# A change to a kernel

A Trainium2 kernel in raw Bass for eight cores. Each change is traced through the code before it is run; then its result is given, and at the end why.

## The inputs

From the reference program:

~~~python
D_MODEL = 1024
BATCH = 8
SEQ = 2048
DEPTH = 4
N_MIXERS = 3
N_A_LAYERS = (DEPTH + 2) // 3
N_B_LAYERS = (DEPTH + 1) // 3
N_C_LAYERS = DEPTH // 3
A_CHUNK = 128
A_GROUPS = 8
A_WIDTH = 3 * D_MODEL
A_GROUP_DIM = A_WIDTH // A_GROUPS
B_WIDTH = D_MODEL
B_WINDOWS = (2, 4, 8, 16)
B_GROUPS = len(B_WINDOWS)
B_GROUP_DIM = B_WIDTH // B_GROUPS
C_WIDTH = D_MODEL
C_KERNEL = 31
MLP_HIDDEN = 4 * D_MODEL
EPS = 1e-6
kernel_name = "interleaved_gmlp_pool_conformer_trunk"
def setup_inputs(seed: int = 0) -> dict:
    key = jax.random.key(seed)
    ks = iter(jax.random.split(key, 32))
    def nrm(shape, scale):
        return jax.random.normal(next(ks), shape, jnp.float32) * scale
    def gain(shape, noise=0.05):
        return 1.0 + nrm(shape, noise)
    na, nb, nc = N_A_LAYERS, N_B_LAYERS, N_C_LAYERS
    return {
        "x": nrm((BATCH, SEQ, D_MODEL), 1.0),
        "norm_mix": gain((DEPTH, D_MODEL)),
        "norm_mlp": gain((DEPTH, D_MODEL)),
        "norm_final": gain((D_MODEL,)),
        "a_w_in": nrm((na, D_MODEL, 2 * A_WIDTH), D_MODEL ** -0.5),
        "a_b_in": nrm((na, 2 * A_WIDTH), 0.01),
        "a_vn_g": gain((na, A_WIDTH)),
        "a_vn_b": nrm((na, A_WIDTH), 0.01),
        "a_w_s": nrm((na, A_GROUPS, A_CHUNK, A_CHUNK), A_CHUNK ** -0.5),
        "a_b_s": gain((na, A_GROUPS, A_CHUNK), 0.1),
        "a_w_out": nrm((na, A_WIDTH, D_MODEL), A_WIDTH ** -0.5),
        "b_w_in": nrm((nb, D_MODEL, B_WIDTH), D_MODEL ** -0.5),
        "b_w_grp": nrm((nb, B_GROUPS, B_GROUP_DIM, B_GROUP_DIM), B_GROUP_DIM ** -0.5),
        "b_b_grp": nrm((nb, B_GROUPS, B_GROUP_DIM), 0.01),
        "b_scale": gain((nb, B_WIDTH), 0.1),
        "b_w_out": nrm((nb, B_WIDTH, D_MODEL), B_WIDTH ** -0.5),
        "c_w_in": nrm((nc, D_MODEL, 2 * C_WIDTH), D_MODEL ** -0.5),
        "c_w_dw": nrm((nc, C_KERNEL, C_WIDTH), C_KERNEL ** -0.5),
        "c_b_dw": nrm((nc, C_WIDTH), 0.01),
        "c_ln_g": gain((nc, C_WIDTH)),
        "c_ln_b": nrm((nc, C_WIDTH), 0.01),
        "c_w_out": nrm((nc, C_WIDTH, D_MODEL), C_WIDTH ** -0.5),
        "m_w1": nrm((DEPTH, D_MODEL, MLP_HIDDEN), D_MODEL ** -0.5),
        "m_w2": nrm((DEPTH, MLP_HIDDEN, D_MODEL), MLP_HIDDEN ** -0.5),
    }
~~~

## The kernel

This version passes the check below. Parts that the changes do not touch are left out, as marked.

~~~python
import numpy as np
from contextlib import ExitStack
import concourse.bass as bass
import concourse.mybir as mybir
from concourse.bass_utils import run_bass_kernel_spmd
F32 = mybir.dt.float32
BF16 = mybir.dt.bfloat16
AF = mybir.ActivationFunctionType
ALU = mybir.AluOpType
D = 1024
KC = 8
AW = 3072
ACJ = 24
HID = 4096
EPS = 1e-6
# ... lines 16 to 22 stand in the diff
    n = 0
    def add(name, ncols):
        nonlocal n
        cols[name] = n
        n += ncols
# ... lines 28 to 30 left out
    add("norm_final", 8)
    for ia in range(2):
        add(f"a_bu{ia}", ACJ)
        add(f"a_vng{ia}", ACJ)
# ... lines 35 to 41 stand in the diff
    return cols, n
PCOLS, NPCOL = _pvec_layout()
def _cols(v):
    v = np.asarray(v, dtype=np.float32).reshape(-1, 128)
    return np.ascontiguousarray(v.T)
def build_pvec(inp):
    pv = np.zeros((128, NPCOL), dtype=np.float32)
# ... lines 49 to 54 left out
    put("norm_final", inp["norm_final"])
    for ia in range(2):
        put(f"a_bu{ia}", inp["a_b_in"][ia][:AW])
        put(f"a_vng{ia}", inp["a_vn_g"][ia])
# ... lines 59 to 70 stand in the diff
        self.at = {}
        self.count = {}
        self.silent = True
    def start(self, silent):
        self.silent = silent
        self.count = {}
    def up(self, sem, *keys, by=1):
        n = self.count.get(sem, 0) + by
        self.count[sem] = n
        for key in keys:
            if self.silent and key in self.at:
                raise ValueError(f"marked twice: {key}")
            self.at[key] = (sem, n)
        return self.sems[sem], by
# ... lines 85 to 92 left out
    def wait_ge(self, key):
        if key is None or self.marks.silent:
            return
        sem, n = self.marks.at[key]
        if self.seen.get(sem, 0) < n:
            self.seen[sem] = n
            self.e.wait_ge(self.marks.sems[sem], n)
class Ring:
    def __init__(self, n):
        self.n = n
# ... lines 103 to 113 stand in the diff
NT = 4
S = 512 * NT
PHASES = ("a0", "m0", "b1", "m1", "c2", "m2", "a3", "m3")
def xv(l, fb=None):
    return 9 * l + (1 if fb is None else 2 + fb)
def build_program():
    nc = bass.Bass("TRN2", target_bir_lowering=False)
    es = ExitStack()
    dram = {}
    def din(name, shape):
        dram[name] = nc.dram_tensor(name, list(shape), F32, kind="ExternalInput").ap()
# ... lines 125 to 129 left out
    din("a_b_s", (2, 8 * 128))
    din("a_w_out", (2, AW, D))
    din("b_w_in", (1, D, D))
    din("b_w_grp", (1, 4, 256, 256))
# ... lines 134 to 139 stand in the diff
    def sb(name, shape, dt, stack=es):
        return stack.enter_context(nc.sbuf_tensor(name, list(shape), dt))
# ... lines 142 to 148 stand in the diff
    sems = {n: es.enter_context(nc.semaphore(n)) for n in sem_names}
    mark = Marks(sems)
    up = mark.up
    xT = sb("xT", (128, KC, S), F32)
    pv = sb("pv", (128, NPCOL), F32)
    ident = sb("ident", (128, 128), F32)
# ... lines 155 to 157 left out
    onesm = sb("onesm", (128, 128), BF16)
    epst = sb("epst", (128, 1), F32)
    ring = [sb(f"ring{i}", (128, SLOT_ELEMS), BF16) for i in range(NSLOT)]
    sqb = [sb(f"rsq{i}", (128, 512), BF16) for i in range(NSQ)]
    sdb = [sb(f"rsd{i}", (128, 512), F32) for i in range(2)]
# ... lines 163 to 169 stand in the diff
    with ExitStack() as ph:
        a_S = sb("a_S", (128, ACJ, 128), F32, ph)
        a_wmb = sb("a_wmb", (128, 8, 128), BF16, ph)
        a_brow = sb("a_brow", (128, AW), BF16, ph)
# ... lines 174 to 185 left out
    with ExitStack() as ph:
        b_pext = [sb(f"b_pext{i}", (128, KC, 528), F32, ph) for i in range(2)]
        b_tA = sb("b_tA", (128, KC, 528), F32, ph)
        b_tB = sb("b_tB", (128, 6, 528), F32, ph)
# ... lines 190 to 206 stand in the diff
    def slot(r, use):
        return r.of.get(use, 0) if mark.silent else r.of[use]
    def bank(use):
        return banks[slot(bank_ring, use)]
    def w_slot(use, a):
        s = ring[slot(w_ring, use)]
        return s[:].rearrange("p (a b) -> p a b", a=a)
    def before(l, mlp):
# ... lines 215 to 222 stand in the diff
    def pe_stat(pe, k):
        bk = pe_take(pe, ("stat", k))
        for kc in range(KC):
            pe.wait_ge(("sq", k, kc))
            keys = [("sq_taken", k, kc)] + ([("stat", k)] if kc == 7 else [])
            pe.e.matmul(bk[:], lhsT=onesm[:], rhs=sqb[slot(sq_ring, (k, kc))][:], start=(kc == 0), stop=(kc == 7)).then_inc(*up("stat_mm", *keys))
    def pe_mlp(pe, l):
        def w1(i):
            fb, tt = divmod(i, NT)
            if fb == 0:
                pe_stat(pe, ("m", l, tt))
            for fc in range(4):
                bk = pe_take(pe, ("w1", l, i, fc))
                pe.wait_ge(("w", "w1", l, fb))
# ... lines 237 to 243 stand in the diff
        def w2(i):
            fb, tt = divmod(i, NT)
            for dc in range(KC):
                bk = pe_take(pe, ("w2", l, i, dc))
# ... lines 248 to 250 left out
                for fc in range(4):
                    mm = pe.e.matmul(bk[:], lhsT=w[:, fc, dc * 128:(dc + 1) * 128], rhs=m_aT[i % 2][:, fc, :],
                                     start=(fc == 0), stop=(fc == 3))
                keys = [("w2", l, i, dc)] + ([("w_used", ("w2", l, fb))] if tt == 3 and dc == 7 else [])
                mm.then_inc(*up("banks", *keys))
# ... lines 256 to 259 left out
            if i > 28:
                pe_after(pe, l, i - 29)
            w2(i)
        pe_after(pe, l, 3)
# ... lines 264 to 273 stand in the diff
                if tt == 0 and vp == 2:
                    for half in range(2):
                        bk = pe_take(pe, ("tr", l, half))
                        pe.wait_ge(("consts",))
# ... lines 278 to 280 left out
                        tr.then_inc(*up("banks", ("tr", l, half)))
                if tt == 0 and vp == 4:
                    for half in range(2):
                        bk = pe_take(pe, ("rs", l, half))
                        pe.wait_ge(("wmf", l, 1))
                        pe.e.matmul(bk[:], lhsT=onesf[:], rhs=a_wmf[:, half * 4:half * 4 + 4, :], start=True, stop=True).then_inc(
                            *up("banks", ("rs", l, half)))
                for c in range(4):
                    bk = pe_take(pe, ("v", l, tt, vp, c))
# ... lines 290 to 296 left out
                    keys = [("v", l, tt, vp, c)] + ([("w_used", ("wv", l, tt, vp))] if c == 3 else [])
# ... lines 298 to 332 left out
        for tt in range(NT):
# ... lines 334 to 345 left out
    def pe_mixer_b(pe, l):
        def p_part(tt):
            for dc in range(KC):
# ... lines 349 to 352 left out
                for kc in range(KC):
                    mm = pe.e.matmul(bk[:], lhsT=w[:, kc, dc % 4 * 128:(dc % 4 + 1) * 128], rhs=hTp[tt % 2][:, kc, :], start=(kc == 0), stop=(kc == 7))
                keys = [("p", tt, dc)] + ([("w_used", ("bi", tt, dc // 4))] if dc % 4 == 3 else [])
                mm.then_inc(*up("banks", *keys))
        def o_part(tt):
            wg = w_slot(("bg", tt), 16)
            for g in range(4):
                for ec in range(2):
                    bk = pe_take(pe, ("g", tt, g, ec))
                    pe.wait_ge(("w", "bg", tt))
                    pe.wait_ge(("pooled", tt, g))
                    for kk in range(2):
                        mm = pe.e.matmul(bk[:], lhsT=wg[:, g * 2 + kk, ec * 128:(ec + 1) * 128], rhs=b_pooled[:, 2 * g + kk, :], start=(kk == 0), stop=(kk == 1))
                    keys = [("g", tt, g, ec)] + ([("w_used", ("bg", tt))] if (g, ec) == (3, 1) else [])
                    mm.then_inc(*up("banks", *keys))
            for dc in range(KC):
                bk = pe_take(pe, ("bo", tt, dc))
# ... lines 370 to 372 left out
                for kc in range(KC):
                    mm = pe.e.matmul(bk[:], lhsT=w[:, kc, dc % 4 * 128:(dc % 4 + 1) * 128], rhs=b_pooled[:, kc, :], start=(kc == 0), stop=(kc == 7))
                keys = [("bo", tt, dc)] + ([("w_used", ("bo", tt, dc // 4))] if dc % 4 == 3 else [])
                mm.then_inc(*up("banks", *keys))
        p_part(0)
        for tt in range(NT):
            if tt + 1 < NT:
                p_part(tt + 1)
# ... lines 381 to 435 stand in the diff
        for l in range(4):
            (pe_mixer_a, pe_mixer_b, pe_mixer_c)[l % 3](pe, l)
            pe_mlp(pe, l)
    def act_root(act, k, tt, v, dst, free):
        for kc in range(KC):
            i, old = sq_ring.take((k, kc))
            if old is not None:
                act.wait_ge(("sq_taken", *old))
            act.wait_ge(("x", kc, tt, v))
            act.e.activation(out=sqb[i][:], in_=xs(kc, tt), func=AF.Square).then_inc(*up("squares", ("sq", k, kc)))
        act.wait_ge(("stat", k))
        act.wait_ge(free)
        act.e.activation(out=dst, in_=bank(("stat", k))[:], func=AF.Sqrt, bias=epst[:, 0:1], scale=1.0).then_inc(
            *up("inv_root", ("root", k), ("drained", ("stat", k))))
    def act_norm(act, k, tt, v):
        i, old = sd_ring.take(k)
        act_root(act, k, tt, v, sdb[i][:], ("sd_used", old) if old is not None else None)
# ... lines 453 to 459 stand in the diff
            fb, tt = divmod(i, NT)
            if fb == 0:
                act_root(act, ("m", l, tt), tt, xv(l), m_rstd[:, tt, :], before(l, True))
            for fc in range(4):
                act.wait_ge(("rl", l, i, fc))
                act.wait_ge(("w2", l, i - 2, 7) if i > 1 else before(l, True))
                act.e.activation(out=m_aT[i % 2][:, fc, :], in_=m_rl[fc % 2][:], func=AF.Square).then_inc(*up("hidden", ("aT", l, i, fc)))
# ... lines 467 to 508 left out
        for tt in range(NT):
# ... lines 510 to 516 left out
    def act_mixer_b(act, l):
        bs = PCOLS["b_scale"]
        def p_part(tt):
            for dc in range(KC):
                act.wait_ge(("p", tt, dc))
                act.wait_ge(("halo", tt))
                act.wait_ge(before(l, False))
                act.e.activation(out=b_pext[tt % 2][:, dc, 16:528], in_=bank(("p", tt, dc))[:], func=AF.Copy).then_inc(
                    *up("p", ("pext", tt, dc), ("drained", ("p", tt, dc))))
        def o_part(tt):
            for g in range(4):
                for ec in range(2):
# ... lines 529 to 531 left out
                    act.e.activation(out=b_pooled[:, oc, :], in_=bank(("g", tt, g, ec))[:], func=AF.Identity, bias=b_bsp[:, oc:oc + 1],
                                     scale=pv[:, bs + oc:bs + oc + 1]).then_inc(*up("grp", ("y2", tt, oc), ("drained", ("g", tt, g, ec))))
        p_part(0)
        for tt in range(NT):
            if tt + 1 < NT:
                p_part(tt + 1)
            if tt + 2 < NT:
                act_norm(act, ("n", l, tt + 2), tt + 2, xv(l - 1, 7))
# ... lines 540 to 590 stand in the diff
        for l in range(4):
            (act_mixer_a, act_mixer_b, act_mixer_c)[l % 3](act, l)
            act_mlp(act, l)
    def dve_norm(dve, k, l, tt, v, dst, free):
        sd = sdb[slot(sd_ring, k)]
        g = PCOLS[f"norm_mix{l}"]
        dve.wait_ge(("root", k))
        dve.e.reciprocal(out=sd[:], in_=sd[:]).then_inc(*up("inv", ("inv", k)))
        dve.wait_ge(("inv", k))
        dve.wait_ge(("pv",))
        dve.wait_ge(free)
        for kc in range(KC):
            dve.wait_ge(("x", kc, tt, v))
            keys = [("h", l, tt, kc)] + ([("sd_used", k)] if kc == 7 else [])
            dve.e.scalar_tensor_tensor(out=dst[:, kc, :], in0=xs(kc, tt), scalar=pv[:, g + kc:g + kc + 1], in1=sd[:], op0=ALU.mult, op1=ALU.mult).then_inc(
                *up("h", *keys))
    def dve_add(dve, use, dc, tt, v):
        dve.wait_ge(use)
        dve.wait_ge(("x", dc, tt, v - 1))
        dve.e.tensor_tensor(out=xs(dc, tt), in0=bank(use)[:], in1=xs(dc, tt), op=ALU.add).then_inc(
# ... lines 611 to 618 stand in the diff
        g = PCOLS["norm_final"]
        dve.wait_ge(("root", k))
        dve.e.reciprocal(out=sd[:], in_=sd[:]).then_inc(*up("inv", ("inv", k)))
        dve.wait_ge(("inv", k))
        for kc in range(KC):
            dve.wait_ge(("x", kc, tt, xv(3, 7)))
            keys = [("y", kc, tt)] + ([("sd_used", k)] if kc == 7 else [])
            dve.e.scalar_tensor_tensor(out=xs(kc, tt), in0=xs(kc, tt), scalar=pv[:, g + kc:g + kc + 1], in1=sd[:], op0=ALU.mult, op1=ALU.mult).then_inc(
                *up("scaled", *keys))
    def dve_mlp(dve, l):
        g = PCOLS[f"norm_mlp{l}"]
        def w1(i):
            fb, tt = divmod(i, NT)
            if fb == 0:
# ... lines 633 to 639 stand in the diff
            for fc in range(4):
                dve.wait_ge(("w1", l, i, fc))
                dve.wait_ge(("inv", ("m", l, tt)))
                dve.wait_ge(("aT", l, i, fc - 2) if fc > 1 else ("aT", l, i - 1, fc + 2) if i else before(l, True))
                dve.e.scalar_tensor_tensor(out=m_rl[fc % 2][:], in0=bank(("w1", l, i, fc))[:], scalar=0.0, in1=m_rstd[:, tt, :], op0=ALU.max, op1=ALU.mult).then_inc(
                    *up("relu", ("rl", l, i, fc), ("drained", ("w1", l, i, fc))))
# ... lines 646 to 676 left out
                        dve.e.scalar_tensor_tensor(out=a_S[:, cj, :], in0=bank(("rs", l, g // 4))[:, g % 4 * 128:(g % 4 + 1) * 128],
                                                   scalar=pv[:, vb + cj:vb + cj + 1], in1=a_bsb[:, g, :], op0=ALU.mult, op1=ALU.add).then_inc(
                            *up("gain_bias", *keys))
# ... lines 680 to 702 left out
        v0 = 0 if l == 0 else xv(l - 1, 7)
# ... lines 704 to 709 left out
        for tt in range(NT):
# ... lines 711 to 719 left out
    def dve_mixer_b(dve, l):
        bg, bs = PCOLS["b_bgrp"], PCOLS["b_scale"]
        v0 = xv(l - 1, 7)
# ... lines 723 to 727 left out
                dve.e.tensor_copy(out=b_pext[tt % 2][:, :, 0:16], in_=b_pext[(tt - 1) % 2][:, :, 512:528]).then_inc(*up("halo", ("halo", tt)))
        def sums(tt):
# ... lines 730 to 741 left out
            for g, src in enumerate((b_tA[:, 0:2, :], b_tB[:, 0:2, :], b_tA[:, 4:6, :], b_tB[:, 4:6, :])):
                wn = B_WINDOWS[g]
                dve.e.scalar_tensor_tensor(out=b_pooled[:, 2 * g:2 * g + 2, :], in0=src[:, :, 16:W], scalar=1.0 / wn, in1=p[:, 2 * g:2 * g + 2, 16:W],
                                           op0=ALU.mult, op1=ALU.subtract).then_inc(*up("pooled", ("pooled" if tt else "pooled_", tt, g)))
                if tt == 0:
# ... lines 747 to 749 left out
                    dve.e.tensor_tensor(out=b_fx[:, :, 0:n], in0=src[:, :, 16:16 + n], in1=invc[:, 0:n].unsqueeze(1).broadcast_to([128, 2, n]), op=ALU.mult).then_inc(
# ... lines 751 to 753 left out
                    dve.e.tensor_tensor(out=b_pooled[:, 2 * g:2 * g + 2, 0:n], in0=b_fx[:, :, 0:n], in1=p[:, 2 * g:2 * g + 2, 16:16 + n], op=ALU.subtract).then_inc(
                        *up("pooled", ("pooled", 0, g), ("fixed", g)))
        dve.wait_ge(before(l, False))
        dve.e.tensor_tensor(out=b_bsp[:], in0=pv[:, bg:bg + 8], in1=pv[:, bs:bs + 8], op=ALU.mult).then_inc(*up("bsp", ("bsp",)))
        halo(0)
        for tt in range(NT):
            sums(tt)
            if tt + 1 < NT:
                halo(tt + 1)
            if tt + 2 < NT:
                dve_norm(dve, ("n", l, tt + 2), l, tt + 2, v0, hTp[tt % 2], ("p", tt, 7))
# ... lines 765 to 840 stand in the diff
            (dve_mixer_a, dve_mixer_b, dve_mixer_c)[l % 3](dve, l)
            dve_mlp(dve, l)
    def load(pool, use, src, shape):
        a, b = shape
        i, old = w_ring.take(use)
        if old is not None:
            pool.wait_ge(("w_used", old))
        if a * b == SLOT_ELEMS:
            dst = ring[i][:].rearrange("p (a b) -> p a b", a=a)
        else:
            dst = ring[i][:, 0:a * b].rearrange("p (a b) -> p a b", a=a)
        pool.e.dma_start(out=dst, in_=src, max_dma_last_dim=8192).then_inc(*up("w_in%d" % i, ("w", *use), by=16))
    def rows(w, lo, hi):
        return w[:, lo:hi].rearrange("(kc p) f -> p kc f", p=128)
# ... lines 855 to 873 left out
        for tt in range(NT):
# ... lines 875 to 881 left out
    def pool_mixer_b(pool, l):
# ... lines 883 to 886 left out
        for tt in range(NT):
            if tt + 1 < NT:
                p_part(tt + 1)
            load(pool, ("bg", tt), dram["b_w_grp"][0].rearrange("g (kk p) e -> p (g kk) e", p=128), (8, 256))
# ... lines 891 to 906 stand in the diff
        pool.e.memset(onesm[:], 1.0 / D).then_inc(*up("consts"))
        pool.e.memset(epst[:], EPS).then_inc(*up("consts"))
        pool.wait_ge(("onesf",))
        pool.e.affine_select(out=ident[:], in_=onesf[:], pattern=[[1, 128]], compare_op=ALU.is_equal, fill=0.0, base=0, channel_multiplier=-1).then_inc(
# ... lines 911 to 918 left out
    def sp_program(e):
        sp = Engine(e, mark)
        def load_x(tt, after):
            sp.wait_ge(after)
            for h in range(2):
                sp.e.dma_start(out=xT[:, h * 4:h * 4 + 4, tt * 512:(tt + 1) * 512],
                               in_=dram["x"][h * 512:(h + 1) * 512, tt * 512:(tt + 1) * 512].rearrange("(kc p) s -> p kc s", p=128)).then_inc(
# ... lines 926 to 939 left out
        for tt in range(NT):
# ... lines 941 to 944 left out
        for tt in range(NT):
# ... lines 946 to 964 left out
WEIGHTS = ("a_w_in", "a_b_in", "a_w_s", "a_w_out", "b_w_in", "b_w_grp", "b_w_out", "c_w_in", "c_w_out", "m_w1", "m_w2")
def kernel(**inputs):
    x = np.asarray(inputs["x"], dtype=np.float32)
# ... lines 968 to 973 stand in the diff
    return np.stack([np.ascontiguousarray(np.asarray(r["out"], dtype=np.float32).T) for r in res.results], axis=0)
~~~

## The check

Each version is built for the chip and then run in the instruction-level simulator with its race detector on. The run must end, and the outputs must be finite and agree with the reference within bounds. A version can fail by a data race, a semaphore race, a deadlock, NaN or inf, wrong values, a read of memory that it has not written, or a refusal by the build. The simulator fills memory that was never written with NaN and refuses most reads of bytes that still belong to an earlier tile.

## Change 1, to the kernel above

~~~diff
--- before.py
+++ after.py
@@ -16,7 +16,7 @@
 B_WINDOWS = (2, 4, 8, 16)
 CK = 31
 NSLOT = 5
-NSQ = 6
+NSQ = 5
 SLOT_ELEMS = 4096
 def _pvec_layout():
     cols = {}
@@ -35,7 +35,6 @@
         add(f"a_vnb{ia}", ACJ)
     add("b_bgrp", 8)
     add("b_scale", 8)
-    add("c_wdw", CK * 8)
     add("c_bdw", 8)
     add("c_lng", 8)
     add("c_lnb", 8)
@@ -59,12 +58,21 @@
         put(f"a_vnb{ia}", inp["a_vn_b"][ia])
     put("b_bgrp", np.asarray(inp["b_b_grp"][0]).reshape(-1))
     put("b_scale", inp["b_scale"][0])
-    wdw = np.asarray(inp["c_w_dw"][0], dtype=np.float32).reshape(CK, 8, 128)
-    pv[:, PCOLS["c_wdw"]:PCOLS["c_wdw"] + CK * 8] = wdw.transpose(2, 1, 0).reshape(128, 8 * CK)
     put("c_bdw", inp["c_b_dw"][0])
     put("c_lng", inp["c_ln_g"][0])
     put("c_lnb", inp["c_ln_b"][0])
     return pv
+def build_toep(w_dw):
+    w = np.asarray(w_dw, dtype=np.float32).reshape(CK, 8, 4, 32)
+    out = np.zeros((4, 32, 8, 2, 32, 32), dtype=np.float32)
+    for t in range(32):
+        for to in range(32):
+            k0, k1 = CK - 1 - to + t, t - to - 2
+            if 0 <= k0 < CK:
+                out[:, t, :, 0, :, to] = w[k0].transpose(1, 0, 2)
+            if 0 <= k1 < CK:
+                out[:, t, :, 1, :, to] = w[k1].transpose(1, 0, 2)
+    return np.ascontiguousarray(out.reshape(128, 8, 2 * 32 * 32))
 class Marks:
     def __init__(self, sems):
         self.sems = sems
@@ -103,11 +111,12 @@
         self.of = {}
         self.restart()
     def restart(self):
-        self.i = 0
+        self.order = list(range(self.n))
         self.held = [None] * self.n
-    def take(self, use):
-        slot = self.i % self.n
-        self.i += 1
+    def take(self, use, among=None):
+        slot = next(s for s in self.order if among is None or s in among)
+        self.order.remove(slot)
+        self.order.append(slot)
         old, self.held[slot] = self.held[slot], use
         self.of[use] = slot
         return slot, old
@@ -134,6 +143,7 @@
     din("b_w_out", (1, D, D))
     din("c_w_in", (1, D, 2 * D))
     din("c_w_out", (1, D, D))
+    din("toep", (128, 8, 2048))
     din("m_w1", (4, D, HID))
     din("m_w2", (4, HID, D))
     out_d = nc.dram_tensor("out", [D, S], F32, kind="ExternalOutput").ap()
@@ -142,7 +152,7 @@
     sem_names = ["x_in%d" % i for i in range(8)] + ["pv_in", "consts", "invc", "banks", "stat_mm", "squares", "inv_root",
                  "inv", "h", "mh", "relu", "hidden", "x_sum", "sel", "brow", "masked", "wmb", "gain_bias", "gelu_v", "v_stat",
                  "aggr", "v_root", "v_inv", "v_norm", "gelu_u", "gate", "gated", "bsp", "halo", "p", "sums", "pooled", "grp",
-                 "identb", "taps", "sig", "glu", "conv", "conv_sq", "mean", "var", "cinv", "cent", "z", "scaled"]
+                 "sig", "glu", "yT", "clear", "spread", "spread_p", "toep0", "toep1", "conv", "conv2", "acc", "mean", "var", "cinv", "cent", "z", "scaled"]
     sem_names += ["w_in%d" % i for i in range(NSLOT)]
     sem_names += ["%s%d" % (n, i) for i in range(2) for n in ("ws_in", "bs_in", "bv_in")]
     sem_names += ["out%d" % i for i in range(16)]
@@ -163,7 +173,7 @@
     hTp = [sb(f"hTp{i}", (128, KC, 512), BF16) for i in range(2)]
     banks = [es.enter_context(nc.psum_tensor(f"bank{i}", [128, 512], F32)) for i in range(8)]
     with ExitStack() as ph:
-        m_hT = sb("m_hT", (128, KC, S), BF16, ph)
+        h_all = hTp + [sb(f"m_hT{i}", (128, KC, 512), BF16, ph) for i in (2, 3)]
         m_aT = [sb(f"m_aT{i}", (128, 4, 512), BF16, ph) for i in range(2)]
         m_rl = [sb(f"m_rl{i}", (128, 512), F32, ph) for i in range(2)]
         m_rstd = sb("m_rstd", (128, NT, 512), F32, ph)
@@ -190,17 +200,17 @@
         b_pooled = sb("b_pooled", (128, KC, 512), BF16, ph)
         b_bsp = sb("b_bsp", (128, 8), F32, ph)
         b_fx = sb("b_fx", (128, 2, 16), F32, ph)
-    CW = 544
     with ExitStack() as ph:
-        c_identb = sb("c_identb", (128, 128), BF16, ph)
-        c_yext = sb("c_yext", (128, KC, CW), BF16, ph)
-        c_dg = [sb(f"c_dg{i}", (128, CK, 128), BF16, ph) for i in range(2)]
-        c_acc = [sb(f"c_acc{i}", (128, KC, 512), F32, ph) for i in range(2)]
-        c_msq = sb("c_msq", (128, 512), F32, ph)
+        c_reg = sb("c_reg", (128, 32768), BF16, ph)
+        c_y = sb("c_y", (128, 2, 512), BF16, ph)
         c_sg = [sb(f"c_sg{i}", (128, 512), F32, ph) for i in range(2)]
-        c_mean = sb("c_mean", (128, 512), F32, ph)
-        c_rstd = sb("c_rstd", (128, 512), F32, ph)
-        c_nr = [sb(f"c_nr{i}", (128, 512), F32, ph) for i in range(2)]
+        c_rs1 = sb("c_rs1", (128, 512), F32, ph)
+    c_yT = [c_reg[:, 16384 + dc * 2048:16384 + (dc + 1) * 2048].rearrange("p (b c) -> p b c", c=32) for dc in range(KC)]
+    c_acc = [c_reg[:, dc * 4096:(dc + 1) * 4096].bitcast(F32) for dc in range(KC)]
+    c_rs = [c_y[:].rearrange("p a b -> p (a b)").bitcast(F32), c_rs1[:]]
+    c_mean = [sdb[0], sdb[1]]
+    c_nr = c_sg
+    c_cT = [h[:].rearrange("p a b -> p (a b)").bitcast(F32) for h in hTp]
     bank_ring, w_ring, sq_ring, sd_ring = Ring(8), Ring(NSLOT), Ring(NSQ), Ring(2)
     def xs(kc, tt):
         return xT[:, kc, tt * 512:(tt + 1) * 512]
@@ -215,8 +225,8 @@
         if mlp:
             return ("x", 7, 3, xv(l))
         return ("x", 7, 3, xv(l - 1, 7)) if l else None
-    def pe_take(pe, use):
-        i, old = bank_ring.take(use)
+    def pe_take(pe, use, among=None):
+        i, old = bank_ring.take(use, among)
         if old is not None:
             pe.wait_ge(("drained", old))
         return banks[i]
@@ -237,7 +247,7 @@
                 pe.wait_ge(("mh", l, tt, 7))
                 w = w_slot(("w1", l, fb), 8)
                 for kc in range(KC):
-                    mm = pe.e.matmul(bk[:], lhsT=w[:, kc, fc * 128:(fc + 1) * 128], rhs=m_hT[:, kc, tt * 512:(tt + 1) * 512],
+                    mm = pe.e.matmul(bk[:], lhsT=w[:, kc, fc * 128:(fc + 1) * 128], rhs=h_all[tt][:, kc, :],
                                      start=(kc == 0), stop=(kc == 7))
                 keys = [("w1", l, i, fc)] + ([("w_used", ("w1", l, fb))] if tt == 3 and fc == 3 else [])
                 mm.then_inc(*up("banks", *keys))
@@ -264,10 +274,8 @@
     def pe_after(pe, l, tt):
         if l == 3:
             pe_stat(pe, ("f", 3, tt))
-        elif tt < ahead(l + 1):
+        elif tt < 2:
             pe_stat(pe, ("n", l + 1, tt))
-    def ahead(l):
-        return 1 if l == 2 else 2
     def pe_mixer_a(pe, l):
         def v_part(tt):
             for vp in range(6):
@@ -381,55 +389,76 @@
             if tt + 2 < NT:
                 pe_stat(pe, ("n", l, tt + 2))
             o_part(tt)
+    LOW, HIGH = (0, 1, 2, 3), (4, 5, 6, 7)
     def pe_mixer_c(pe, l):
-        def front_a(tt):
+        def glu(tt):
             for dc in range(KC):
                 for n in ("ca", "cg"):
                     bk = pe_take(pe, (n, tt, dc))
-                    pe.wait_ge(("w", n, tt, dc // 4))
+                    pe.wait_ge(("w", n, dc // 4))
                     pe.wait_ge(("h", l, tt, 7))
-                    w = w_slot((n, tt, dc // 4), 8)
+                    w = w_slot((n, dc // 4), 8)
                     for kc in range(KC):
-                        mm = pe.e.matmul(bk[:], lhsT=w[:, kc, dc % 4 * 128:(dc % 4 + 1) * 128], rhs=hTp[0][:, kc, :], start=(kc == 0), stop=(kc == 7))
-                    keys = [(n, tt, dc)] + ([("w_used", (n, tt, dc // 4))] if dc % 4 == 3 else [])
-                    mm.then_inc(*up("banks", *keys))
-        def front_b(tt):
-            for dc in range(KC):
-                bk = pe_take(pe, ("cv", tt, dc))
-                pe.wait_ge(("taps", tt, dc))
-                pe.wait_ge(("glu", tt, dc))
-                for k in range(CK):
-                    mm = pe.e.matmul(bk[:], lhsT=c_dg[dc % 2][:, k, :], rhs=c_yext[:, dc, 2 + k:514 + k], start=(k == 0), stop=(k == CK - 1))
-                mm.then_inc(*up("banks", ("cv", tt, dc)))
-            bm = pe_take(pe, ("cm", tt))
-            bq = pe_take(pe, ("cq", tt))
-            for dc in range(KC):
-                for bk, n in ((bm, "cm"), (bq, "cq")):
-                    pe.wait_ge(("sq", (n, tt), dc))
-                    keys = [("sq_taken", (n, tt), dc)] + ([(n, tt)] if dc == 7 else [])
-                    pe.e.matmul(bk[:], lhsT=onesm[:], rhs=sqb[slot(sq_ring, ((n, tt), dc))][:], start=(dc == 0), stop=(dc == 7)).then_inc(
-                        *up("stat_mm", *keys))
+                        mm = pe.e.matmul(bk[:], lhsT=w[:, kc, dc % 4 * 128:(dc % 4 + 1) * 128], rhs=hTp[tt % 2][:, kc, :], start=(kc == 0), stop=(kc == 7))
+                    mm.then_inc(*up("banks", (n, tt, dc)))
+        def conv(dc):
+            y = c_yT[dc]
+            pe.wait_ge(("spread", dc, 1))
+            pe.wait_ge(("spread", dc, 3))
+            pe.wait_ge(("yT", 3, dc))
+            for j in range(4):
+                bk = pe_take(pe, ("cv", dc, j), LOW)
+                for c in range(8):
+                    w0, w1 = (w_slot((n, dc % 2), 32)[:, j * 8 + c, :] for n in ("ca", "cg"))
+                    pe.e.matmul(bk[:, c * 64:(c + 1) * 64], lhsT=w0, rhs=y[:, :, j * 8 + c], start=True, stop=False)
+                    mm = pe.e.matmul(bk[:, c * 64 + 1:(c + 1) * 64], lhsT=w1, rhs=y[:, 0:63, j * 8 + c], start=False, stop=True)
+                keys = [("w_used", (n, dc % 2)) for n in ("ca", "cg")] if j == 3 and dc > 5 else []
+                mm.then_inc(*up("banks", ("cv", dc, j), *keys))
+        def stat(bm, bq, tt, dc):
+            for bk, n in ((bm, "cm"), (bq, "cq")):
+                pe.wait_ge(("sq", (n, tt), dc))
+                keys = [("sq_taken", (n, tt), dc)] + ([(n, tt)] if dc == 7 else [])
+                pe.e.matmul(bk[:], lhsT=onesm[:], rhs=sqb[slot(sq_ring, ((n, tt), dc))][:], start=(dc == 0), stop=(dc == 7)).then_inc(
+                    *up("stat_mm", *keys))
+        def back0():
+            bks = [pe_take(pe, ("co", 0, dc)) for dc in range(KC)]
+            for kc in range(KC):
+                pe.wait_ge(("z", 0, kc))
+                for dc in range(KC):
+                    pe.wait_ge(("w", "co", dc // 4))
+                    w = w_slot(("co", dc // 4), 8)
+                    mm = pe.e.matmul(bks[dc][:], lhsT=w[:, kc, dc % 4 * 128:(dc % 4 + 1) * 128], rhs=hTp[0][:, kc, :], start=(kc == 0), stop=(kc == 7))
+                    if kc == 7:
+                        mm.then_inc(*up("banks", ("co", 0, dc)))
         def back(tt):
-            z = hTp[0] if tt == 3 else hTp[1]
             for dc in range(KC):
                 bk = pe_take(pe, ("co", tt, dc))
-                pe.wait_ge(("w", "co", tt, dc // 4))
                 pe.wait_ge(("z", tt, 7))
-                w = w_slot(("co", tt, dc // 4), 8)
+                w = w_slot(("co", dc // 4), 8)
                 for kc in range(KC):
-                    mm = pe.e.matmul(bk[:], lhsT=w[:, kc, dc % 4 * 128:(dc % 4 + 1) * 128], rhs=z[:, kc, :], start=(kc == 0), stop=(kc == 7))
-                keys = [("co", tt, dc)] + ([("w_used", ("co", tt, dc // 4))] if dc % 4 == 3 else [])
+                    mm = pe.e.matmul(bk[:], lhsT=w[:, kc, dc % 4 * 128:(dc % 4 + 1) * 128], rhs=hTp[tt % 2][:, kc, :], start=(kc == 0), stop=(kc == 7))
+                keys = [("co", tt, dc)] + ([("w_used", ("co", dc // 4))] if tt == 3 and dc % 4 == 3 else [])
                 mm.then_inc(*up("banks", *keys))
-        front_a(0)
-        pe_stat(pe, ("n", l, 1))
-        front_b(0)
-        for tt in range(NT):
-            if tt + 1 < NT:
-                front_a(tt + 1)
-                if tt + 2 < NT:
-                    pe_stat(pe, ("n", l, tt + 2))
-                front_b(tt + 1)
-            back(tt)
+        glu(0)
+        pe_stat(pe, ("n", l, 2))
+        glu(1)
+        pe_stat(pe, ("n", l, 3))
+        glu(2)
+        glu(3)
+        held = [(pe_take(pe, ("cm", tt), HIGH), pe_take(pe, ("cq", tt), HIGH)) for tt in range(2)]
+        for dc in range(KC + 2):
+            if dc < KC:
+                conv(dc)
+            if dc > 1:
+                for tt in range(2):
+                    stat(*held[tt], tt, dc - 2)
+        back0()
+        for tt in (2, 3):
+            bm, bq = pe_take(pe, ("cm", tt)), pe_take(pe, ("cq", tt))
+            for dc in range(KC):
+                stat(bm, bq, tt, dc)
+            back(tt - 1)
+        back(3)
     def pe_program(e):
         pe = Engine(e, mark)
         pe.wait_ge(("consts",))
@@ -453,7 +482,7 @@
     def act_after(act, l, tt):
         if l == 3:
             act_norm(act, ("f", 3, tt), tt, xv(3, 7))
-        elif tt < ahead(l + 1):
+        elif tt < 2:
             act_norm(act, ("n", l + 1, tt), tt, xv(l, 7))
     def act_mlp(act, l):
         def w1(i):
@@ -540,51 +569,63 @@
             o_part(tt)
     def act_mixer_c(act, l):
         bd, lg, lb = PCOLS["c_bdw"], PCOLS["c_lng"], PCOLS["c_lnb"]
-        def front_a(tt):
+        def glu(tt):
             for dc in range(KC):
                 act.wait_ge(("cg", tt, dc))
                 act.wait_ge(("glu", tt, dc - 2) if dc > 1 else ("glu", tt - 1, dc + 6) if tt else before(l, False))
                 act.e.activation(out=c_sg[dc % 2][:], in_=bank(("cg", tt, dc))[:], func=AF.Sigmoid).then_inc(
                     *up("sig", ("sig", tt, dc), ("drained", ("cg", tt, dc))))
-        def front_b(tt, lt):
-            for dc in range(KC):
-                act.wait_ge(("cv", tt, dc))
-                act.wait_ge(("cent", tt - 2, dc) if tt > 1 else before(l, False))
-                act.e.activation(out=c_acc[tt % 2][:, dc, :], in_=bank(("cv", tt, dc))[:], func=AF.Identity, bias=pv[:, bd + dc:bd + dc + 1], scale=1.0).then_inc(
-                    *up("conv", ("conv", tt, dc), ("drained", ("cv", tt, dc))))
-                if lt is not None:
-                    if dc == 0:
-                        ln_root(lt)
-                    ln_chunk(lt, dc)
-            for dc in range(KC):
-                for n, func in (("cm", AF.Copy), ("cq", AF.Square)):
-                    i, old = sq_ring.take(((n, tt), dc))
-                    act.wait_ge(("sq_taken", *old))
-                    act.wait_ge(("conv", tt, dc))
-                    act.e.activation(out=sqb[i][:], in_=c_acc[tt % 2][:, dc, :], func=func).then_inc(*up("squares", ("sq", (n, tt), dc)))
+        def evict(dc):
+            for j in (0, 1):
+                act.wait_ge(("cv", dc, j))
+                act.wait_ge(("acc", dc - 2) if dc > 1 else ("cg", 2 + dc, 7))
+                act.e.activation(out=c_cT[dc % 2].rearrange("p (b c) -> p c b", c=32)[:, j * 8:(j + 1) * 8, :],
+                                 in_=bank(("cv", dc, j))[:].rearrange("p (c b) -> p c b", b=64), func=AF.Copy).then_inc(
+                    *up("conv", ("cT", dc, j), ("drained", ("cv", dc, j))))
+        def stat(tt, dc):
+            for n, func in (("cm", AF.Identity), ("cq", AF.Square)):
+                i, old = sq_ring.take(((n, tt), dc))
+                act.wait_ge(("sq_taken", *old))
+                act.wait_ge(("acc", dc))
+                act.e.activation(out=sqb[i][:], in_=c_acc[dc][:, tt * 512:(tt + 1) * 512], func=func, bias=pv[:, bd + dc:bd + dc + 1], scale=1.0).then_inc(
+                    *up("squares", ("sq", (n, tt), dc)))
+        def moments(tt):
             act.wait_ge(("cm", tt))
-            act.wait_ge(("cent", tt - 1, 7) if tt else before(l, False))
-            act.e.activation(out=c_mean[:], in_=bank(("cm", tt))[:], func=AF.Copy).then_inc(*up("mean", ("mean", tt), ("drained", ("cm", tt))))
+            act.wait_ge(("cent", tt - 2, 7) if tt > 1 else ("sd_used", ("n", l, 3)))
+            act.e.activation(out=c_mean[tt % 2][:], in_=bank(("cm", tt))[:], func=AF.Copy).then_inc(*up("mean", ("drained", ("cm", tt))))
+            act.wait_ge(("cq", tt))
+            act.wait_ge(("nr", tt - 2, 7) if tt > 1 else ("yT", 3, 7))
+            act.e.activation(out=c_rs[tt % 2], in_=bank(("cq", tt))[:], func=AF.Copy).then_inc(*up("mean", ("mean", tt), ("drained", ("cq", tt))))
         def ln_root(tt):
             act.wait_ge(("var", tt))
-            act.e.activation(out=c_rstd[:], in_=c_rstd[:], func=AF.Sqrt, bias=epst[:, 0:1], scale=1.0).then_inc(*up("inv_root", ("c_root", tt)))
+            act.e.activation(out=c_rs[tt % 2], in_=c_rs[tt % 2], func=AF.Sqrt, bias=epst[:, 0:1], scale=1.0).then_inc(*up("inv_root", ("c_root", tt)))
         def ln_chunk(tt, dc):
-            z = hTp[0] if tt == 3 else hTp[1]
             act.wait_ge(("nr", tt, dc))
-            act.wait_ge(("cg", 3, 7) if tt == 3 else ("co", tt - 1, 7) if tt else None)
-            act.e.activation(out=z[:, dc, :], in_=c_nr[dc % 2][:], func=AF.Silu, bias=pv[:, lb + dc:lb + dc + 1], scale=pv[:, lg + dc:lg + dc + 1]).then_inc(
+            act.wait_ge(("co", tt - 2, 7) if tt > 1 else ("acc", 7))
+            act.e.activation(out=hTp[tt % 2][:, dc, :], in_=c_nr[dc % 2][:], func=AF.Silu, bias=pv[:, lb + dc:lb + dc + 1], scale=pv[:, lg + dc:lg + dc + 1]).then_inc(
                 *up("z", ("z", tt, dc)))
-        front_a(0)
-        act_norm(act, ("n", l, 1), 1, xv(l - 1, 7))
-        front_b(0, None)
-        for tt in range(NT - 1):
-            front_a(tt + 1)
-            if tt + 2 < NT:
-                act_norm(act, ("n", l, tt + 2), tt + 2, xv(l - 1, 7))
-            front_b(tt + 1, tt)
-        ln_root(3)
-        for dc in range(KC):
-            ln_chunk(3, dc)
+        glu(0)
+        act_norm(act, ("n", l, 2), 2, xv(l - 1, 7))
+        glu(1)
+        act_norm(act, ("n", l, 3), 3, xv(l - 1, 7))
+        glu(2)
+        glu(3)
+        for dc in range(KC + 1):
+            if dc < KC:
+                evict(dc)
+            if dc > 0:
+                for tt in range(2):
+                    stat(tt, dc - 1)
+        moments(0)
+        moments(1)
+        for tt in range(NT):
+            ln_root(tt)
+            for dc in range(KC):
+                ln_chunk(tt, dc)
+                if tt < 2:
+                    stat(tt + 2, dc)
+            if tt < 2:
+                moments(tt + 2)
     def act_program(e):
         act = Engine(e, mark)
         act.wait_ge(("consts",))
@@ -611,8 +652,8 @@
             *up("x_sum", ("x", dc, tt, v), ("drained", use)))
     def dve_after(dve, l, tt):
         if l < 3:
-            if tt < ahead(l + 1):
-                dve_norm(dve, ("n", l + 1, tt), l + 1, tt, xv(l, 7), hTp[tt % 2], None)
+            if tt < 2:
+                dve_norm(dve, ("n", l + 1, tt), l + 1, tt, xv(l, 7), hTp[tt], ("w1", l, 28 + tt, 3))
             return
         k = ("f", 3, tt)
         sd = sdb[slot(sd_ring, k)]
@@ -633,7 +674,7 @@
                 dve.wait_ge(before(l, True))
                 for kc in range(KC):
                     dve.wait_ge(("x", kc, tt, xv(l)))
-                    dve.e.tensor_scalar(out=m_hT[:, kc, tt * 512:(tt + 1) * 512], in0=xs(kc, tt), scalar1=pv[:, g + kc:g + kc + 1], scalar2=None, op0=ALU.mult).then_inc(
+                    dve.e.tensor_scalar(out=h_all[tt][:, kc, :], in0=xs(kc, tt), scalar1=pv[:, g + kc:g + kc + 1], scalar2=None, op0=ALU.mult).then_inc(
                         *up("mh", ("mh", l, tt, kc)))
                 dve.wait_ge(("root", ("m", l, tt)))
                 dve.e.reciprocal(out=m_rstd[:, tt, :], in_=m_rstd[:, tt, :]).then_inc(*up("inv", ("inv", ("m", l, tt))))
@@ -765,76 +806,85 @@
             for dc in range(KC):
                 dve_add(dve, ("bo", tt, dc), dc, tt, xv(l))
     def dve_mixer_c(dve, l):
-        wd = PCOLS["c_wdw"]
+        bd = PCOLS["c_bdw"]
         v0 = xv(l - 1, 7)
-        def taps(tt, dc):
-            dve.wait_ge(("cv", tt, dc - 2) if dc > 1 else ("cv", tt - 1, dc + 6) if tt else before(l, False))
-            dve.wait_ge(("identb",))
-            col = wd + dc * CK
-            dve.e.tensor_tensor(out=c_dg[dc % 2][:], in0=c_identb[:].unsqueeze(1).broadcast_to([128, CK, 128]),
-                                in1=pv[:, col:col + CK].unsqueeze(2).broadcast_to([128, CK, 128]), op=ALU.mult).then_inc(*up("taps", ("taps", tt, dc)))
-        def front_a(tt):
-            if tt == 0:
-                dve.e.memset(c_yext[:, :, 0:32], 0.0).then_inc(*up("halo", ("c_halo", 0)))
-            else:
-                dve.wait_ge(("glu", tt - 1, 7))
-                dve.wait_ge(("cv", tt - 1, 7))
-                dve.e.tensor_copy(out=c_yext[:, :, 0:32], in_=c_yext[:, :, 512:544]).then_inc(*up("halo", ("c_halo", tt)))
-            dve.wait_ge(("c_halo", tt))
+        def glu(tt):
             for dc in range(KC):
                 dve.wait_ge(("ca", tt, dc))
                 dve.wait_ge(("sig", tt, dc))
-                dve.e.tensor_tensor(out=c_yext[:, dc, 32:CW], in0=bank(("ca", tt, dc))[:], in1=c_sg[dc % 2][:], op=ALU.mult).then_inc(
+                dve.wait_ge(("yT", tt, dc - 2) if dc > 1 else ("yT", tt - 1, dc + 6) if tt else None)
+                dve.e.tensor_tensor(out=c_y[:, dc % 2, :], in0=bank(("ca", tt, dc))[:], in1=c_sg[dc % 2][:], op=ALU.mult).then_inc(
                     *up("glu", ("glu", tt, dc), ("drained", ("ca", tt, dc))))
-        def front_b(tt, lt):
-            for dc in range(KC):
-                if dc + 2 < KC:
-                    taps(tt, dc + 2)
-                if lt is not None:
-                    if dc == 0:
-                        ln_head(lt)
-                    ln_chunk(lt, dc)
-            dve.wait_ge(("cq", tt))
-            dve.e.tensor_copy(out=c_rstd[:], in_=bank(("cq", tt))[:]).then_inc(*up("var", ("msq_in", tt), ("drained", ("cq", tt))))
+                dve.wait_ge(("glu", tt, dc))
+                dve.e.transpose(out=c_yT[dc][:, tt * 16:(tt + 1) * 16, :].rearrange("p b c -> p (b c)"), in_=c_y[:, dc % 2, :]).then_inc(*up("yT", ("yT", tt, dc)))
+        def clear(i):
+            dve.wait_ge(("cg", 3, 3 + 4 * i))
+            for n in ("ca", "cg"):
+                dve.e.memset(w_slot((n, i), 32).rearrange("p a b -> p (a b)").bitcast(F32), 0.0).then_inc(*up("clear", ("clear", n, i)))
+        def spread(dc, q):
+            lo, hi = 32 * q, 32 * q + 32
+            for part, n in enumerate(("ca", "cg")):
+                dve.wait_ge(("toep", dc))
+                dve.wait_ge(("clear", n, dc % 2))
+                dve.wait_ge(("cv", dc - 2, 3) if dc > 1 else None)
+                src = w_slot(("toep", dc), 4)[lo:hi, 2 * (dc % 2) + part, :].rearrange("p (c t) -> p c t", t=32)
+                keys = [("spread", dc, q)] if part else []
+                dve.e.tensor_copy(out=w_slot((n, dc % 2), 32)[lo:hi, :, lo:hi], in_=src).then_inc(*up("spread", *keys))
+        def evict(dc):
+            for j in (2, 3):
+                dve.wait_ge(("cv", dc, j))
+                dve.e.tensor_copy(out=c_cT[dc % 2].rearrange("p (b c) -> p c b", c=32)[:, j * 8:(j + 1) * 8, :],
+                                  in_=bank(("cv", dc, j))[:].rearrange("p (c b) -> p c b", b=64)).then_inc(
+                    *up("conv2", ("cT", dc, j), ("drained", ("cv", dc, j))))
+            dve.wait_ge(("cT", dc, 1))
+            dve.wait_ge(("cT", dc, 3))
+            dve.e.transpose(out=c_acc[dc], in_=c_cT[dc % 2]).then_inc(*up("acc", ("acc", dc)))
         def ln_head(tt):
+            rs, tmp = c_rs[tt % 2], c_nr[0]
             dve.wait_ge(("mean", tt))
-            dve.e.tensor_tensor(out=c_msq[:], in0=c_mean[:], in1=c_mean[:], op=ALU.mult).then_inc(*up("var", ("mm", tt)))
+            dve.wait_ge(("z", tt - 1, 6) if tt else None)
+            dve.e.tensor_tensor(out=tmp[:], in0=c_mean[tt % 2][:], in1=c_mean[tt % 2][:], op=ALU.mult).then_inc(*up("var", ("mm", tt)))
             dve.wait_ge(("mm", tt))
-            dve.e.tensor_tensor(out=c_rstd[:], in0=c_rstd[:], in1=c_msq[:], op=ALU.subtract).then_inc(*up("var", ("var", tt)))
+            dve.e.tensor_tensor(out=rs, in0=rs, in1=tmp[:], op=ALU.subtract).then_inc(*up("var", ("var", tt)))
             dve.wait_ge(("c_root", tt))
-            dve.e.reciprocal(out=c_rstd[:], in_=c_rstd[:]).then_inc(*up("cinv", ("cinv", tt)))
+            dve.e.reciprocal(out=rs, in_=rs).then_inc(*up("cinv", ("cinv", tt)))
         def ln_chunk(tt, dc):
             nr = c_nr[dc % 2]
-            dve.wait_ge(("conv", tt, dc))
+            dve.wait_ge(("acc", dc))
             dve.wait_ge(("mean", tt))
+            dve.wait_ge(("var", tt))
             dve.wait_ge(("z", tt, dc - 2) if dc > 1 else ("z", tt - 1, dc + 6) if tt else None)
-            dve.e.tensor_tensor(out=nr[:], in0=c_acc[tt % 2][:, dc, :], in1=c_mean[:], op=ALU.subtract).then_inc(*up("cent", ("cent", tt, dc)))
+            dve.e.scalar_tensor_tensor(out=nr[:], in0=c_acc[dc][:, tt * 512:(tt + 1) * 512], scalar=pv[:, bd + dc:bd + dc + 1], in1=c_mean[tt % 2][:],
+                                       op0=ALU.add, op1=ALU.subtract).then_inc(*up("cent", ("cent", tt, dc)))
             dve.wait_ge(("cent", tt, dc))
             dve.wait_ge(("cinv", tt))
-            dve.e.tensor_tensor(out=nr[:], in0=nr[:], in1=c_rstd[:], op=ALU.mult).then_inc(*up("cent", ("nr", tt, dc)))
+            dve.e.tensor_tensor(out=nr[:], in0=nr[:], in1=c_rs[tt % 2], op=ALU.mult).then_inc(*up("cent", ("nr", tt, dc)))
         def back(tt):
             for dc in range(KC):
                 dve_add(dve, ("co", tt, dc), dc, tt, xv(l))
         dve.wait_ge(before(l, False))
-        dve.e.tensor_copy(out=c_identb[:], in_=ident[:]).then_inc(*up("identb", ("identb",)))
-        taps(0, 0)
-        taps(0, 1)
-        front_a(0)
-        dve_norm(dve, ("n", l, 1), l, 1, v0, hTp[0], ("cg", 0, 7))
-        front_b(0, None)
-        for tt in range(NT):
-            if tt + 1 < NT:
-                taps(tt + 1, 0)
-                taps(tt + 1, 1)
-                front_a(tt + 1)
-                if tt + 2 < NT:
-                    dve_norm(dve, ("n", l, tt + 2), l, tt + 2, v0, hTp[0], ("cg", tt + 1, 7))
-                front_b(tt + 1, tt)
-                if tt + 2 == NT:
-                    ln_head(3)
-                    for dc in range(KC):
-                        ln_chunk(3, dc)
-            back(tt)
+        glu(0)
+        dve_norm(dve, ("n", l, 2), l, 2, v0, hTp[0], ("cg", 0, 7))
+        glu(1)
+        dve_norm(dve, ("n", l, 3), l, 3, v0, hTp[1], ("cg", 1, 7))
+        glu(2)
+        glu(3)
+        for i in range(2):
+            clear(i)
+            spread(i, 2)
+            spread(i, 3)
+        for dc in range(KC):
+            evict(dc)
+            if dc + 2 < KC:
+                spread(dc + 2, 2)
+                spread(dc + 2, 3)
+        for tt in range(NT):
+            ln_head(tt)
+            if tt:
+                back(tt - 1)
+            for dc in range(KC):
+                ln_chunk(tt, dc)
+        back(3)
     def dve_program(e):
         dve = Engine(e, mark)
         for l in range(4):
@@ -891,16 +941,38 @@
             for h in range(2):
                 load(pool, ("bo", tt, h), rows(dram["b_w_out"][0], h * 512, h * 512 + 512), (8, 512))
     def pool_mixer_c(pool, l):
-        def front_a(tt):
+        for h in range(2):
             for n, o in (("ca", 0), ("cg", D)):
-                for h in range(2):
-                    load(pool, (n, tt, h), rows(dram["c_w_in"][0], o + h * 512, o + h * 512 + 512), (8, 512))
-        front_a(0)
-        for tt in range(NT):
-            if tt + 1 < NT:
-                front_a(tt + 1)
-            for h in range(2):
-                load(pool, ("co", tt, h), rows(dram["c_w_out"][0], h * 512, h * 512 + 512), (8, 512))
+                load(pool, (n, h), rows(dram["c_w_in"][0], o + h * 512, o + h * 512 + 512), (8, 512))
+        i, old = w_ring.take(("toep", 0))
+        pool.wait_ge(("w_used", old))
+        for dc in range(KC):
+            w_ring.of[("toep", dc)] = i
+        def toep(dc):
+            pool.wait_ge(("spread", dc - 2, 1) if dc > 1 else None)
+            pool.wait_ge(("spread", dc - 2, 3) if dc > 1 else None)
+            pool.e.dma_start(out=ring[i][:, dc % 2 * 2048:(dc % 2 + 1) * 2048], in_=dram["toep"][:, dc, :], max_dma_last_dim=8192).then_inc(
+                *up("toep%d" % (dc % 2), ("toep", dc), by=16))
+        def spread(dc, q):
+            lo, hi = 32 * q, 32 * q + 32
+            for part, n in enumerate(("ca", "cg")):
+                pool.wait_ge(("toep", dc))
+                pool.wait_ge(("clear", n, dc % 2))
+                pool.wait_ge(("cv", dc - 2, 3) if dc > 1 else None)
+                src = w_slot(("toep", dc), 4)[lo:hi, 2 * (dc % 2) + part, :].rearrange("p (c t) -> p c t", t=32)
+                keys = ([("spread", dc, q)] + ([("w_used", ("toep", 0))] if dc == 7 else [])) if part else []
+                if q == 0:
+                    keys = keys[:1]
+                pool.e.tensor_copy(out=w_slot((n, dc % 2), 32)[lo:hi, :, lo:hi], in_=src).then_inc(*up("spread_p", *keys))
+        toep(0)
+        toep(1)
+        for dc in range(KC):
+            spread(dc, 0)
+            spread(dc, 1)
+            if dc + 2 < KC:
+                toep(dc + 2)
+        for h in range(2):
+            load(pool, ("co", h), rows(dram["c_w_out"][0], h * 512, h * 512 + 512), (8, 512))
     def pool_program(e):
         pool = Engine(e, mark)
         pool.e.memset(onesf[:], 1.0).then_inc(*up("consts", ("onesf",)))
@@ -968,6 +1040,7 @@
     shared = {n: np.ascontiguousarray(np.asarray(inputs[n], dtype=np.float32)) for n in WEIGHTS}
     shared["a_b_s"] = np.ascontiguousarray(np.asarray(inputs["a_b_s"], dtype=np.float32)).reshape(2, 8 * 128)
     shared["pvec"] = build_pvec(inputs)
+    shared["toep"] = build_toep(np.asarray(inputs["c_w_dw"])[0])
     nc = build_program()
     maps = [dict(shared, x=np.ascontiguousarray(x[i].T)) for i in range(N_CORES)]
     res = run_bass_kernel_spmd(nc, maps, core_ids=list(range(N_CORES)))
~~~

### Trace

**Step 1. The diff, in order.**
- `NSQ` 6 → 5: `sqb` and `sq_ring` lose one slot.
- `c_wdw` leaves `pv`. `build_toep` makes a (128, 8, 2048) input, declared by `din("toep", ...)`.
- `Ring.take` gains `among`; `pe_take` passes it on for PSUM banks.
- Semaphore names change (`yT`, `clear`, `spread`, `spread_p`, `toep0/1`, `conv2`, `acc`).
- MLP input becomes `h_all`: `hTp[0..1]` plus two new tiles.
- Mixer C buffers: `c_reg`, `c_y`, `c_sg`, `c_rs1`, with views `c_yT`, `c_acc`, `c_rs`, `c_mean`, `c_nr`, `c_cT`.
- `ahead` is removed, so two norms run ahead for every layer.
- Mixer C is rewritten on PE, ACT, DVE and Pool.

**Step 2. Space.** Mixer C's old tiles take 256+8704+15872+32768+2048+4096+2048+2048+4096 = 71936 B per partition. The new ones take 65536+2048+4096+2048 = 73728 B, which is 1792 more. The smaller `sqb` saves 1024 B and `pv` saves 992 B. The MLP phase loses 16 KiB. Nothing grows overall.

**Step 3. Toeplitz arithmetic.** The old code reads `c_yext[:, dc, 2 + k:514 + k]` with time 0 at column 32, so output `to` uses input `to - 30 + k`. The same 32-block gives k = 30 - to + t, equal to `CK - 1 - to + t`. The previous block gives `t - to - 2`. Both match. `y[:, 0:63, ...]` into columns `c * 64 + 1:(c + 1) * 64` shifts by one block, with nothing before block 0.

**Step 4. PSUM bits in `conv`.** Each `start=True` clears the whole bank's bits. Does this spoil earlier columns? For c = 1 the clear comes after columns 0–63 have received both matmuls, and clearing leaves data alone, as the Trainium skill's PSUM page states. Each pair is finished before the next begins.

**Step 5. Moved norms and `hTp` in the MLP.** `dve_after` writes `hTp[tt]` after `("w1", l, 28 + tt, 3)`, the last w1 product reading `h_all[tt]` (fb = 7). The MLP's own writes wait on `before(l, True)`, the mixer's final residual. These are covered.

**Step 6. Overlap in `c_reg`.** `c_acc[4]` covers elements 16384–20479, which are `c_yT[0]` and `c_yT[1]`; `c_acc[7]` covers `c_yT[6]` and `c_yT[7]`. Could a transpose overwrite an input still needed? `c_acc[dc]` is written after `cT(dc, 1)` and `cT(dc, 3)`, both following `cv(dc, j)`. When `c_acc[7]` is written, conv 7 is done; for dc = 4 only `yT[0]` and `yT[1]` are lost. Matmuls complete in program order, so this holds.

**Step 7. `c_cT` on `hTp`.** ACT waits for `acc(dc - 2)`, or `cg(2 + dc, 7)` at first. DVE's copies wait only on `cv(dc, j)`. Is `acc(dc - 2)` ordered before them? `conv(dc)` waits on `("spread", dc, 3)`, which DVE issues after `evict(dc - 2)`, including its transpose. The strict FIFO DVE queue supports that chain.

**Step 8. Weight slots.** The layer takes five slots: ca0, cg0, ca1, cg1, toep. `clear(i)` waits for `cg(3, 3 + 4 * i)`, the last product reading that half. Pool and DVE fill disjoint 32-partition blocks, each waiting for `toep`, `clear` and `cv(dc - 2, 3)`. `w_used(("toep", 0))` comes only from Pool's last copy, so might a later load overwrite toep under DVE's `spread(7, 3)`? Two later loads take ca1 and cg1 first; Pool thereby waits for `cv(7, 3)`, which followed `spread(7, 3)`. That order is closed. Each toep parity has its own semaphore.

**Step 9. Banks.** `held` takes four distinct HIGH banks; `conv` cycles over LOW. `back0` takes all eight: HIGH after `moments(0)` and `moments(1)`, LOW after `cv(7, j)` is drained. ACT issues both moments before `ln_root(0)`, so these takes proceed.

**Step 10. The square ring during `conv`.** ACT runs `evict(dc)` and then stats for dc - 1: four entries (cm and cq, tt 0 and 1). PE runs `conv(dc)` and then stats for dc - 2. With five slots, `stat(1)` on ACT needs entries of `stat(0)` taken; PE takes them after `conv(2)`. `conv(2)` needs only evictions of dc = 1, issued before ACT's `stat(0)`. At the end PE's iterations 8 and 9 consume dc = 6 and 7. This part advances.

**Step 11. The square ring during the first back product.** ACT for tt = 0 runs:
`ln_chunk(tt, dc)` then `if tt < 2: stat(tt + 2, dc)`.
Each `stat(2, dc)` takes two of five slots and waits `act.wait_ge(("sq_taken", *old))`. Take the old entries from tt = 0 and 1 as all consumed.
- dc = 0: z(0,0), then cm and cq of (2,0): entries 1 and 2.
- dc = 1: z(0,1), then entries 3 and 4.
- dc = 2: z(0,2), then cm as entry 5. The cq entry is the sixth, so the ring returns the slot of `(("cm", 2), 0)` and ACT waits for its `sq_taken`.

Who marks that? Only PE's `stat(bm, bq, 2, 0)`, in `for tt in (2, 3)`, which stands after `back0()`.

**Step 12. Can PE reach that stat?** `back0` runs `for kc in range(KC): pe.wait_ge(("z", 0, kc))`. It passes kc = 0, 1, 2 and then needs z(0, 3). ACT issues z(0, 3) only at dc = 3, after the sixth square entry. Could the wait be met by an older count? `stat_mm` is incremented only by PE's statistics matmuls; the awaited mark is the first after `stat` of (1, 7), one above the value reached. PE issues no such matmul before finishing `back0`.

**Step 13. Escape routes.** DVE can run ahead only to nr(0, 4), whose buffer waits on z(0, 2); nr(0, 5) waits on z(0, 3). It cannot issue ACT's instruction or raise `stat_mm`. Pool has only weight loads left in layer 2. No engine breaks the cycle: ACT waits for PE's stat matmul, and PE waits for ACT's z(0, 3). Even six slots would stop, at dc = 3.

**Step 14. Other aliases.** `c_rs[0]` on `c_y` waits for yT(3, 7), and `c_mean` on `sdb` waits for `sd_used` of the last norm. `c_nr[0]` as scratch waits for z(tt - 1, 6). The checked orders hold.

**Step 15. Weighing.** No earlier race, unwritten read or illegal operand was found in the printed lines. The cycle of steps 11–12 follows from program order on two queues and a ring of five, so it occurs on every schedule. The forecast is that layer 2 hangs with ACT at the cq entry of (2, 2) and PE at z(0, 3).

Verdict before the run: it deadlocks (chance of passing: 3 in 100).

### Result

The version deadlocked.

~~~text
DeadlockException: Deadlock detected!
simulate(): machine quiescent with 5 timeline(s) still parked — deadlock:
  Core 0: PE waits for ACT, ACT waits for PE.
  Core 0: PE is stuck at I-21608 (EventSemaphore, just before kernel.py:430): z (Sem156) is 3 and must be >= 4. ACT I-2390 (Activation, kernel.py:605) would add 1, but comes 3 instructions after I-2387, where ACT is stuck; 28 more instructions would add to it.
  Core 0: ACT is stuck at I-2387 (EventSemaphore, just before kernel.py:590): stat_mm (Sem112) is 192 and must be >= 193. PE I-21656 (Matmult, kernel.py:421) would add 1, but comes 48 instructions after I-21608, where PE is stuck; 159 more instructions would add to it.
  Core 0: PL is stuck at I-471 (EventSemaphore, just before kernel.py:902): banks (Sem111) is 1284 and must be >= 1312. PE I-21645 (Matmult, kernel.py:430) would add 1, but comes 37 instructions after I-21608, where PE is stuck; 1123 more instructions would add to it.
  Core 0: DVE is stuck at I-7642 (EventSemaphore, just before kernel.py:857): z (Sem156) is 3 and must be >= 4. ACT I-2390 (Activation, kernel.py:605) would add 1, but comes 3 instructions after I-2387, where ACT is stuck; 28 more instructions would add to it.
  Core 0: SP is stuck at I-60 (EventSemaphore, just before kernel.py:1002): x_sum (Sem120) is 576 and must be >= 864. DVE I-7664 (TensorTensor, kernel.py:651) would add 1, but comes 22 instructions after I-7642, where DVE is stuck; 575 more instructions would add to it.
~~~

## Trying a fix

Steps 11 and 12: ACT awaits `stat_mm` 193, PE awaits `z` 4. Tile 2's squares must follow all eight `z`. Behind that, `cm` 2 needs a bank DVE frees only after `ln_head(1)`, whose root follows `moments(2)`; `back(tt - 1)` must therefore come first.

~~~diff
--- before.py
+++ after.py
@@ -623,7 +623,7 @@
             for dc in range(KC):
                 ln_chunk(tt, dc)
-                if tt < 2:
+            if tt < 2:
+                for dc in range(KC):
                     stat(tt + 2, dc)
-            if tt < 2:
                 moments(tt + 2)
     def act_program(e):
@@ -880,7 +880,7 @@
                 spread(dc + 2, 3)
         for tt in range(NT):
-            ln_head(tt)
             if tt:
                 back(tt - 1)
+            ln_head(tt)
             for dc in range(KC):
                 ln_chunk(tt, dc)
~~~

`back0` now gets all eight `z` before any tile 2 square. DVE drains `co` 0 without awaiting root 1, so PE can take banks for `cm` and `cq` 2; the same order closes for tile 3. Ring order, counts and space stay unchanged, and each buffer keeps its waits. What remains is a race or wrong value in the code after this point, which the hang hid and no run has reached; the traced orders make that unlikely. Chance of passing: 84 in 100.

The patched version passed the check.

The run confirms that the two hunks together cure the hang in the simulator; a chip was not tried, and neither hunk ran alone. Two phrases claim too much. "must follow all eight `z`": `stat(2, 0)` and `stat(2, 1)` take four of five slots and could stay. "must therefore come first": ACT could instead issue `ln_root(1)` before tile 2's squares, and likewise `ln_root(2)` before tile 3's. Given up is the interleaving of squares with `ln_chunk`, and `ln_head` ahead of `back(tt - 1)`.

## Why change 1 failed

Two in-order queues hang when the instruction that each one awaits stands behind the other's wait; that order is in the code. The passing kernel had the same slot wait, but there PE ran `front_b(tt + 1)`, statistics included, before `back(tt)`.

The second cycle, read from the code and shown by no run, follows the same rule through banks. `back0()` holds all eight, so the next `cm` needs one that DVE's `back(0)` drains. In the failing order DVE first finishes `ln_head(1)`, which needs ACT's `ln_root(1)`, and that stands behind `moments(2)`, which needs that `cm`.

A chip would hang too (not run).

The trace in hindsight. Steps 11 and 12 decided it, and step 15 named both waits as the message reports them. Step 13's limit for DVE also agrees, since DVE waits there on `z` too.

Step 10 is false in "needs only evictions of dc = 1": `conv(2)` also waits for `("spread", 2, 1)`, `("spread", 2, 3)` and `("yT", 3, 2)`. Its conclusion that this part advances stands, as the run reached `back0`.

The result bears out step 10's ring flow and step 9's bank takes up to `back0`. The trace did not follow the takes after it, where the second cycle lies. Steps 5 and 14 concern orders that the failing run had only partly reached; the patched version, which passed, shows no objection to them in the simulator.

To carry over. When producer work for a later tile is interleaved into a loop that feeds an earlier tile, count the ring entries taken before the loop ends. Where they exceed the free slots, check that the consumer frees the excess without first needing output that the loop gives only after the blocked take. Then follow the consumer's own next takes, such as banks, back to the engine that frees them.
